# A change to a kernel

A Trainium2 kernel in raw Bass. Each change is traced through the code before it is run; then its result is given, and at the end why.

## The inputs

From the reference program:

~~~python
D_MODEL = 1024
BATCH = 1
SEQ = 512
DEPTH = 1
MLA_HEADS = 4
QK_NOPE_DIM = 64
QK_ROPE_DIM = 32
V_HEAD_DIM = 64
Q_RANK = D_MODEL // 4
KV_RANK = D_MODEL // 8
ROPE_BASE = 10000.0
Q_BLOCK = 128
SG_GROUPS = 4
SG_WIDTH = D_MODEL // 4
SG_CHUNK = 128
CONV_WIDTH = D_MODEL // 4
CONV_K = 3
POOL_WINDOWS = (2, 4, 8, 16)
POOL_WIDTH = D_MODEL // 4
POOL_GROUP = POOL_WIDTH // 4
N_BRANCH = 4
D_FF = 4 * D_MODEL
EPS = 1e-6
N_IN = Q_RANK + KV_RANK + QK_ROPE_DIM + 2 * SG_WIDTH + 3 * CONV_WIDTH + POOL_WIDTH + N_BRANCH * D_MODEL
_first_inputs = first_inputs
_narrow_inputs = first_inputs
N_HEADS_ATTN = 8
HEAD_DIM_ATTN = 64
V_DIM_ATTN = 2 * HEAD_DIM_ATTN
ATTN_WIDTH = N_HEADS_ATTN * V_DIM_ATTN
SSM_WIDTH = D_MODEL
SSM_HEADDIM = 64
N_HEADS_SSM = SSM_WIDTH // SSM_HEADDIM
SSM_GROUPS = 4
SSM_HEADS_PER_GROUP = N_HEADS_SSM // SSM_GROUPS
SSM_STATE = 128
CONV_WIDTH_2 = 5
CONV_CH = SSM_WIDTH + 2 * SSM_GROUPS * SSM_STATE
CHUNK = 128
D_MIX = ATTN_WIDTH + SSM_WIDTH
def setup_inputs(seed=0):
    out = dict(first_inputs(seed))
    for name, value in second_inputs(seed + 1).items():
        if name != "x":
            out[name + "_2"] = value
    for name, value in third_inputs(seed + 2).items():
        if name != "x":
            out[name + "_3"] = value
    return out
def setup_inputs(seed=0):
    import zlib
    import numpy as np
    out = dict(_drawn_inputs(seed))
    spreads = {}
    factors = {'cmp_pe_v_3': 4.774, 'ln1_g_3': 2.701, 'moe_b_group_3': 7.665}
    for name, (base, spread) in spreads.items():
        noise = np.random.default_rng([zlib.crc32(name.encode()), seed]).standard_normal(out[name].shape)
        drawn = base * np.exp(spread * noise) if base else spread * noise
        out[name] = __import__('jax').numpy.asarray(drawn.astype(out[name].dtype))
    for name, factor in factors.items():
        out[name] = (out[name] * factor).astype(out[name].dtype)
    return out
~~~

## The kernel

This version passes the check below. Parts that the changes do not touch are left out, as marked.

~~~python
import math
from contextlib import ExitStack
import numpy as np
import concourse.bass as bass
from concourse import mybir
F32 = mybir.dt.float32
I32 = mybir.dt.int32
U32 = mybir.dt.uint32
ALU = mybir.AluOpType
ACT = mybir.ActivationFunctionType
AX = mybir.AxisListType
P = 128
S = 512
D = 1024
NT = S // P
KD = D // P
# ... lines 17 to 20 left out
    def __init__(self, sem):
        self.sem, self.base, self.sent = sem, 0, 0
    def up(self, by=1):
        self.sent += by
        return by
    def at(self, n):
        return self.base + n
class Stage:
    def __init__(self, c, late=False):
        self.c, self.late, self.started = c, late, []
    def __enter__(self):
        return self
    def run(self, eng, program):
        if not (self.late and eng is self.c.nc.tensor):
            self.c.enter(eng)
        program(eng)
        self.started.append(eng)
    def tensor(self, program):
        self.run(self.c.nc.tensor, program)
    def vector(self, program):
        self.run(self.c.nc.vector, program)
    def scalar(self, program):
        self.run(self.c.nc.scalar, program)
    def gpsimd(self, program):
        self.run(self.c.nc.gpsimd, program)
    def sync(self, program):
        self.run(self.c.nc.sync, program)
    def __exit__(self, *failure):
        if failure[0]:
            return
        nc, c = self.c.nc, self.c
        for eng in (nc.tensor, nc.vector, nc.scalar, nc.gpsimd, nc.sync):
            if eng not in self.started:
                c.enter(eng)
            eng.drain().then_inc(c.stage_left.sem, 1)
        c.stages += 1
class Core:
    def __init__(self, nc, ctx):
        self.stage_left, self.stages = Signal(ctx.enter_context(nc.semaphore("stage_left"))), 0
        self.nc, self.ctx = nc, ctx
        self.signals = {}
        self.arena = ctx.enter_context(nc.sbuf_tensor("arena", [P, 12 * UNIT], F32))
        self.banks = [ctx.enter_context(nc.psum_tensor(f"bank{i}", [P, 512], F32)) for i in range(8)]
        self.chunks = []
        self.at = {}
        self.loaded = [Signal(ctx.enter_context(nc.semaphore(f"weights_loaded{i}"))) for i in range(RING)]
        self.arrived = {}
        self.freed = {}
        self.issued = 0
# ... lines 70 to 72 left out
    def sb(self, name, shape, dt=F32):
        return self.ctx.enter_context(self.nc.sbuf_tensor(name, shape, dt))
    def sig(self, name):
        if name not in self.signals:
            self.signals[name] = Signal(self.ctx.enter_context(self.nc.semaphore(name)))
        s = self.signals[name]
        s.base = s.sent
        return s
    def region(self, unit, off, *shape):
        n = int(np.prod(shape))
        v = self.arena[:, int(unit * UNIT) + off:int(unit * UNIT) + off + n]
        if len(shape) == 2:
            v = v.rearrange("p (a b) -> p a b", a=shape[0])
        if len(shape) == 3:
            v = v.rearrange("p (a b c) -> p a b c", a=shape[0], b=shape[1])
        return v
    def plan(self, key, *parts):
        self.at[key] = len(self.chunks)
# ... lines 91 to 114 left out
        count = 16 * sum(len(self.chunks[m][1]) for m in range(n % RING, n + 1, RING))
        eng.wait_ge(self.loaded[n % RING].sem, count)
        return self.slot(key)
    def release(self, key, sig):
        self.freed[self.at[key]] = (sig.sem, sig.sent)
# ... lines 120 to 158 left out
        def emptier(eng, who, between=None):
# ... lines 160 to 184 left out
    who, count = turn[-7 % len(turn)]
# ... lines 186 to 195 left out
        at = 0
# ... lines 197 to 219 left out
    squared, mean, root, done = (c.sig(x) for x in ("squares_summed", "mean_ready", "root_ready", "inverse_ready"))
# ... lines 221 to 242 left out
def to_features(c, source, dst, gain=None, width=D):
# ... lines 244 to 256 left out
def attention_by_features(c, units, batches, scale, probs, negated, numbers, causal, late=False):
    least, total, factor = (numbers[:, 8 * n:8 * n + 8] for n in range(3))
    of = lambda row, u: row[:, u % 8:u % 8 + 1]
    scores, lowest, exps, inverted, scaled, flipped, copied, mixed, finished, made = (c.sig(n) for n in (
        "scores_ready", "maximum_ready", "probs_ready", "inverse_ready", "probs_scaled", "probs_turned", "turned_copied",
        "mixed_ready", "output_written", "iota_made"))
# ... lines 263 to 288 left out
                    pe.wait_ge(finished.sem, finished.at(evacuations_before(batches[w // per]["room"])))
# ... lines 290 to 343 left out
def products_by_tile(c, pe, keys, hidden, tail, filled, ready, turned, source, follow=None, first_turned=(), freed=(),
                     route=None, last_input=None):
    total, k0 = hidden.shape[1], 0
    def add_chunk(k0, w, i, halves=(0, 1)):
        for half in halves:
# ... lines 349 to 353 left out
        signal, count = ready(i)
        pe.wait_ge(signal.sem, count)
        for half in range(2):
# ... lines 357 to 398 left out
def down_and_layer_norm(c, keys, hidden, gain_row, bias_row, rows, eps, tail=1,
                        meanwhile=None, follow=None, route=None):
# ... lines 401 to 506 left out
EPS1 = 1e-6
# ... lines 508 to 514 left out
    for half in range(2):
# ... lines 516 to 523 left out
def features_from(c, key, xT, dsts, empties=None):
    groups = []
    n = len(dsts)
    for j in range(n):
        w = c.slot(key)[0]
        pairs = [(w[:, k, j * P:(j + 1) * P], xT[:, k, :]) for k in range(xT.shape[1])]
# ... lines 530 to 532 left out
def tokens_from(c, key, xT, cols, dsts, empties=None, who=None, last=True):
    groups = []
    for i in range(NT):
        w = c.slot(key)[0]
        pairs = [(xT[:, k, i * P:(i + 1) * P], w[:, k, cols[0]:cols[1]]) for k in range(xT.shape[1])]
# ... lines 538 to 549 left out
class Sevens:
    ORDER = (1, 5, 6, 7, 2, 3, 4)
    AHEAD = (((0, 1), (0, 2), (1, 1), (0, 5), (1, 2)) + tuple((0, m) for m in (6, 7, 3, 4)) +
             tuple((1, m) for m in (5, 6, 7, 3, 4)))
    def __init__(self, c, steps, xT, combos, sums, parts, n_parts=4, follows=False):
        self.c, self.steps, self.follows = c, steps, follows
        tag = "next_" if follows else ""
        self.b = [xT[:, 4 * k:4 * k + 4, 256 * t:256 * t + 256] for k in range(2) for t in range(2)]
        room = c.region(*combos, 4 * 4, 256).rearrange("p (n k) t -> p n k t", n=4)
        self.t = [room[:, n] for n in range(4)]
        self.s1, self.s2, self.s4 = (c.region(sums[0], sums[1] + n * 1024, 4, 256) for n in range(3))
        self.parts = ([c.region(unit, at, 2, 256) for unit, at in parts] if len(parts) > 2 else
                      [c.region(parts[0], parts[1] + n * 512, 2, 256) for n in range(n_parts)])
        self.of_12, self.of_6, self.of_53, self.of_74, self.of_12_ahead = (
            c.banks[n][:, :].rearrange("p (m t) -> p m t", m=2) for n in range(5))
        self.first_ahead = c.spare[:, 0:512].rearrange("p (m t) -> p m t", m=2)
        self.product, self.summed, self.combined, self.first_copied, self.fifth_copied = (c.sig(tag + n) for n in (
            "product_done", "weights_summed", "activations_summed", "first_product_copied", "fifth_product_copied"))
        self.joined, self.joined_three, self.c11_done, self.c12_done, self.c21_done, self.c22_done = (
# ... lines 569 to 574 stand in the diff
        return self.follows and n == 1
    def sum_12(self, n):
        return self.of_12_ahead if self.is_ahead(n) else self.of_12
    def first_of(self, n):
        return self.first_ahead if self.is_ahead(n) else self.parts[0]
    def done(self, n, number):
        at = self.AHEAD.index((n, number)) if self.follows and n < 2 else 7 * n + self.ORDER.index(number)
        return self.product.at(at + 1)
    def a(self, n):
        return quarters(self.c.slot(self.steps[n][0]))
    def multiply(self, pe, w, x, bank, by_token, fresh):
        for m in range(2):
            cols = slice(m * P, (m + 1) * P)
            for k in range(4):
                lhsT, rhs = (x[:, k, cols], w[:, k, :]) if by_token else (w[:, k, cols], x[:, k, :])
                last = pe.matmul(bank[:, m, :], lhsT, rhs, start=fresh and m == 0 and k == 0, stop=k == 3,
                                 skip_group_check=True)
        last.then_inc(self.product.sem, self.product.up())
    def one(self, pe, n, number):
        key, by_token, kind, dsts = self.steps[n]
        a11, a12, a21, a22 = self.a(n)
        b11, b12, b21, b22 = self.b
        t1, t2, t3, t4 = self.t
        if number == 1:
            self.c.weights(pe, key)
            if n and not self.is_ahead(n):
                pe.wait_ge(self.c11_done.sem, self.c11_done.at(n))
# ... lines 602 to 635 left out
    def pe(self, pe, n, numbers=None):
        for number in numbers or self.ORDER:
            self.one(pe, n, number)
        self.c.release(self.steps[n][0], self.product)
    def sums(self, dve, n, number):
        a11, a12, a21, a22 = self.a(n)
# ... lines 642 to 647 left out
        elif number == 2:
            dve.wait_ge(self.summed.sem, self.summed.at(4 * n + 1))
            if n:
                dve.wait_ge(self.product.sem, self.done(n - 1, 6))
# ... lines 652 to 654 left out
        else:
            dve.wait_ge(self.summed.sem, self.summed.at(4 * n + 2))
            if n:
                dve.wait_ge(self.product.sem, self.done(n - 1, 3))
            last = dve.tensor_tensor(self.s4, a12, self.s2, ALU.subtract)
        last.then_inc(self.summed.sem, self.summed.up())
    def start(self, dve, turned=()):
        b11, b12, b21, b22 = self.b
        t1, t2, t3, t4 = self.t
        self.sums(dve, 0, 1)
        for signal, count in turned:
            dve.wait_ge(signal.sem, signal.at(count))
        dve.tensor_tensor(t1, b12, b11, ALU.subtract).then_inc(self.combined.sem, self.combined.up())
        self.sums(dve, 0, 2)
        dve.wait_ge(self.combined.sem, self.combined.at(1))
        dve.tensor_tensor(t2, b22, t1, ALU.subtract).then_inc(self.combined.sem, self.combined.up())
        self.sums(dve, 0, 3)
        dve.tensor_tensor(t3, b22, b12, ALU.subtract).then_inc(self.combined.sem, self.combined.up())
        self.sums(dve, 0, 4)
        dve.wait_ge(self.combined.sem, self.combined.at(2))
        dve.tensor_tensor(t4, b21, t2, ALU.subtract).then_inc(self.combined.sem, self.combined.up())
    def dve(self, dve, n):
        key, by_token, kind, dsts = self.steps[n]
        first, (fifth, both, three) = self.first_of(n), self.parts[1:4]
# ... lines 679 to 688 stand in the diff
            dve.wait_ge(self.c12_done.sem, self.c12_done.at(n))
            dve.wait_ge(self.c21_done.sem, self.c21_done.at(n))
        dve.tensor_tensor(both, first, self.of_6, ALU.add).then_inc(self.joined.sem, self.joined.up())
# ... lines 692 to 697 stand in the diff
            dve.wait_ge(self.c22_done.sem, self.c22_done.at(n))
        dve.tensor_tensor(three, both, self.of_74, ALU.add).then_inc(self.joined_three.sem, self.joined_three.up())
# ... lines 700 to 716 stand in the diff
            dve.tensor_tensor(dsts[1], dsts[1], c22, ALU.mult).then_inc(self.order.sem, self.order.up())
        if self.leaves and not more:
            self.left_at = self.done(n, 4)
            for s in (self.c11_done, self.c12_done, self.c22_done):
                dve.wait_ge(s.sem, s.at(n + 1))
        else:
            dve.wait_ge(self.product.sem, self.done(n, 4))
            dve.tensor_tensor(c21, both, self.of_74, ALU.add).then_inc(self.c21_done.sem, self.c21_done.up())
            if kind == "gated":
                dve.wait_ge(self.c11_done.sem, self.c11_done.at(n + 1))
                dve.wait_ge(self.c21_done.sem, self.c21_done.at(n + 1))
                dve.tensor_tensor(dsts[0], dsts[0], c21, ALU.mult).then_inc(self.order.sem, self.order.up())
            if not more:
# ... lines 730 to 732 left out
    def banks_left(self):
        return tuple((s.sem, s.sent) for s in (self.c11_done, self.c12_done, self.c22_done, self.joined))
    def close(self, dve, joined, closed):
# ... lines 736 to 738 left out
        dve.tensor_tensor(c21, self.parts[2], self.of_74, ALU.add).then_inc(joined.sem, joined.up())
        dve.wait_ge(joined.sem, joined.at(1))
# ... lines 741 to 745 left out
    def copy_first(self, act, n):
        act.wait_ge(self.product.sem, self.done(n, 1))
        act.activation(self.first_of(n), self.sum_12(n), ACT.Copy).then_inc(self.first_copied.sem, self.first_copied.up())
    def act(self, act, n):
        key, by_token, kind, dsts = self.steps[n]
        fifth = self.parts[1]
        if not self.follows or n > 1:
# ... lines 753 to 758 stand in the diff
        act.activation(fifth, self.of_53, ACT.Copy).then_inc(self.fifth_copied.sem, self.fifth_copied.up())
        def lower_right():
            act.wait_ge(self.c22_done.sem, self.c22_done.at(n + 1))
            self.finish(act, kind, 3, dsts[3], dsts[3], self.finished)
        if kind not in ("copied", "gated") and not self.between:
            lower_right()
        act.wait_ge(self.product.sem, self.done(n, 2))
        if self.weighed:
            act.wait_ge(self.weighed[0].sem, self.weighed[1])
        if self.held:
            self.held(act, n)
        if kind == "copied":
            act.activation(dsts[0], self.sum_12(n), ACT.Copy).then_inc(self.c11_done.sem, self.c11_done.up())
        elif kind == "gated":
            act.activation(dsts[0], self.sum_12(n), ACT.Silu).then_inc(self.c11_done.sem, self.c11_done.up())
# ... lines 774 to 789 left out
        elif kind in ("silu", "gelu"):
# ... lines 791 to 801 left out
class Follower:
    def __init__(self, c, steps, xT, combos, sums, parts, n_parts=4, tables=None, asides=None):
        self.sevens = Sevens(c, steps, xT, combos, sums, parts, n_parts, True)
        self.tables, self.asides = tables, asides or {}
    def pe_first(self, pe, turned):
        for signal, count in turned:
# ... lines 808 to 812 left out
        for signal, count in freed:
            pe.wait_ge(signal.sem, signal.at(count))
        for n, number in ((1, 1), (0, 5), (1, 2)):
# ... lines 816 to 820 left out
    def dve(self, dve, turned):
        self.sevens.start(dve, turned)
        for n in range(len(self.sevens.steps)):
            self.sevens.dve(dve, n)
            if n in self.asides:
                self.asides[n][0](dve)
    def act(self, act):
        self.sevens.copy_first(act, 1)
        for n in range(len(self.sevens.steps)):
            self.sevens.act(act, n)
            if n in self.asides:
                self.asides[n][1](act)
        if self.sevens.finished.sent > self.sevens.finished.base:
            act.wait_ge(self.sevens.finished.sem, self.sevens.finished.sent)
class RowSevens:
    ORDER = (1, 5, 6, 7, 2, 3, 4)
    ROUND = (1, 5, 6, 7, 3, 2, 4)
    def __init__(self, c, name, hidden, combos, sums, parts, rows):
        self.c, self.hidden, self.rows = c, hidden, rows
        self.one_half, self.closing, self.late = hidden.shape[1] <= KD, None, None
        total = hidden.shape[1]
        self.steps = [((name, half, k), k, n) for half in range(2) for k, n in chunks_of_rows(total)]
        self.per_half, self.last = len(self.steps) // 2, len(self.steps) - 1
        room = c.region(*combos, 8 * S).rearrange("p (g k m b q) -> p g b k m q", g=2, k=4, m=2, b=2)
# ... lines 845 to 848 left out
        room = c.region(*parts[0], 1024)
        self.first, self.both, self.three = (room[:, n * 256:n * 256 + 256] for n in range(3))
        self.both_three = room[:, 256:768]
        self.first_three = room.rearrange("p (a b) -> p a b", a=2)[:, :, 0:256]
        self.product, self.summed, self.combined, self.first_copied, self.fifth_copied = (c.sig(n) for n in (
            "product_done", "weights_summed", "activations_summed", "first_product_copied", "fifth_product_copied"))
        self.joined, self.joined_three, self.c11_done, self.c12_done, self.c21_done, self.c22_done, self.half_made = (
            c.sig(n) for n in ("two_products_joined", "three_products_joined", "c11_done", "c12_done", "c21_done",
                               "c22_done", "half_of_c12_done"))
# ... lines 858 to 865 left out
        half = n // self.per_half
# ... lines 867 to 874 left out
        bank = 3 * m + (self.ORDER.index(number) - 1) // 2
# ... lines 876 to 885 left out
        (a11, a12, a21, a22), (b11, b12, b21, b22), (t1, t2, t3, t4), (s1, s2, s4) = self.quarters(n)
        return {1: (a11, b11), 5: (s1, t1), 6: (s2, t2), 7: (a21, t3), 2: (a12, b21), 3: (s4, b22), 4: (a22, t4)}
    def wait_for_sums(self, pe, n, number):
        new_features = not self.one_half or n == 0
        if number in (5, 6, 7):
            pe.wait_ge(self.summed.sem, self.summed.at(4 * n + number - 4))
            if new_features:
                pe.wait_ge(self.combined.sem, self.combined.at(4 * n + number - 4))
        elif number == 3:
            pe.wait_ge(self.summed.sem, self.summed.at(4 * n + 4))
        elif number == 4 and new_features:
            pe.wait_ge(self.combined.sem, self.combined.at(4 * n + 4))
# ... lines 898 to 905 left out
        opening = n == self.per_half
# ... lines 907 to 912 left out
        for j, number in enumerate(self.ORDER):
# ... lines 914 to 947 left out
        (a11, a12, a21, a22), (b11, b12, b21, b22), (t1, t2, t3, t4), (s1, s2, s4) = self.quarters(n)
        product, summed, combined = self.product, self.summed, self.combined
# ... lines 950 to 957 left out
        if number in (2, 4):
# ... lines 959 to 973 left out
        first, fifth, both, three = self.parts
        pairs = self.rows[:, :, 0:512].rearrange("p (m u) n -> p u m n", u=2)
        c11, c12, c21, c22 = (pairs[:, 1 - t, :, 256 * f:256 * f + 256] for f in range(2) for t in range(2))
        done = 7 * (self.per_half - 1)
        product = self.product
# ... lines 979 to 1014 left out
    def act(self, act):
        first, fifth = self.parts[0:2]
        done = 7 * (self.per_half - 1)
        act.wait_ge(self.product.sem, self.product.at(done + 1))
        act.activation(first, self.bank(1), ACT.Copy).then_inc(self.first_copied.sem, self.first_copied.up())
        act.wait_ge(self.product.sem, self.product.at(done + 2))
        act.activation(fifth, self.bank(5), ACT.Copy).then_inc(self.fifth_copied.sem, self.fifth_copied.up())
# ... lines 1022 to 1031 left out
    def tiles(self, pe, ready, turned, source, copied, follow, halves_made, route=None):
# ... lines 1033 to 1064 left out
    first = total % KD or KD
# ... lines 1066 to 1068 left out
    for half in range(2):
        for k, n in chunks_of_rows(total):
            c.plan((name, half, k), w[:, k:k + n, half * 512:half * 512 + 512])
def sevens_and_layer_norm(c, name, hidden, gain_row, bias_row, rows, made, eps, follow, before=None,
                          sums=(5, 0), rest=((5, 3072), (5, 3584), (9, 2048), (9, 2560)), route=None,
                          closing=None, late=None):
# ... lines 1075 to 1081 left out
    sevens = RowSevens(c, name, hidden, (1, 0), sums, rest, made)
    sevens.closing, sevens.late = closing, closing[0].banks_left() if closing else late
# ... lines 1084 to 1103 left out
            def join(i):
                dve.scalar_tensor_tensor(out=x[:, i, 0:512], in0=x[:, i, 0:512], scalar=ALPHA, in1=made[:, i, 0:512],
                                         op0=ALU.mult, op1=ALU.add).then_inc(order.sem, order.up())
# ... lines 1107 to 1224 left out
def sevens_and_rms_norm(c, name, hidden, gain_row, rows, made, eps, follow, closing=None):
# ... lines 1226 to 1229 left out
    got, squared, mean, root, added, turned, emptied = (c.sig(n) for n in (
        "rows_loaded_scalar", "squares_summed", "mean_ready", "root_ready", "term_added", "rows_turned",
        "bank_emptied_by_scalar"))
    order, emptied_v = c.sig("vector_order"), c.sig("bank_emptied_by_vector")
    sevens = RowSevens(c, name, hidden, (1, 0), (5, 0), ((5, 3072), (5, 3584), (10, 3072), (10, 3584)), made)
    sevens.closing, sevens.late = closing, closing[0].banks_left() if closing else None
    with Stage(c, sevens.late is not None) as block:
# ... lines 1237 to 1259 left out
            def weigh(i, half):
                cols = slice(half * 512, half * 512 + 512)
                if i and half == 0:
                    dve.wait_ge(added.sem, added.at(i))
                dve.tensor_tensor(work[:, cols], made[:, i, cols], gain[:, cols], ALU.mult).then_inc(order.sem, order.up())
# ... lines 1265 to 1316 left out
        def _(act):
# ... lines 1318 to 1322 left out
            act.dma_start(gain, gain_row.partition_broadcast(P)).then_inc(got.sem, got.up(16))
# ... lines 1324 to 1328 left out
            for m in range(2):
# ... lines 1330 to 1333 left out
                for i in (2 * m, 2 * m + 1):
                    for s in (sevens.c11_done, sevens.c21_done) if i % 2 else (sevens.c12_done,):
# ... lines 1336 to 1342 left out
            follow.act(act)
# ... lines 1344 to 1350 stand in the diff
    gain, work, junk, next_gain = (rows[:, k, :] for k in (0, 1, 2, 7))
    got, squared, mean, root, added, squared2, mean2, root2, normed, turned, emptied = (c.sig(n) for n in (
        "rows_loaded_scalar", "squares_summed", "mean_ready", "root_ready", "term_added", "new_squares_summed",
        "variance_ready", "norm_root_ready", "normed", "rows_turned", "bank_emptied_by_scalar"))
# ... lines 1355 to 1362 stand in the diff
            sevens.tiles(pe, lambda i: (normed, normed.at(i + 1)), turned, source,
# ... lines 1364 to 1369 left out
        def _(dve):
            sevens.sums(dve, 0, 1)
            weigh_last(dve)
            dve.wait_ge(last_weighed.sem, last_weighed.at(1))
# ... lines 1374 to 1377 left out
            def weigh(i, half):
                cols = slice(half * 512, half * 512 + 512)
                if i and half == 0:
                    dve.wait_ge(added.sem, added.at(i))
                dve.tensor_tensor(work[:, cols], made[:, i, cols], gain[:, cols], ALU.mult).then_inc(order.sem, order.up())
# ... lines 1383 to 1501 left out
def setup_constants(c, a):
    nc = c.nc
    c.ident = c.sb("ident", [P, P])
    c.keep_le = c.sb("keep_le", [P, P])
# ... lines 1506 to 1511 stand in the diff
    names = [
# ... lines 1513 to 1520 left out
    for n, group in enumerate(names):
# ... lines 1522 to 1539 left out
    with Stage(c) as block:
        @block.gpsimd
        def _(pool):
# ... lines 1543 to 1548 left out
            pool.affine_select(out=c.ident[:, :], in_=c.ident[:, :], compare_op=ALU.not_equal, fill=1.0,
                                        base=0, pattern=[[-1, P]], channel_multiplier=1).then_inc(set_.sem, set_.up())
            pool.affine_select(out=c.keep_le[:, :], in_=c.keep_le[:, :], compare_op=ALU.is_ge, fill=NEG,
                                        base=0, pattern=[[-1, P]], channel_multiplier=1).then_inc(set_.sem, set_.up())
# ... lines 1553 to 1615 left out
        def _(pe):
            pe.wait_ge(set_.sem, set_.at(1))
            for n in range(2 * NT):
# ... lines 1619 to 1628 left out
                    last = pe.transpose(banks[n][:, j * P:(j + 1) * P], normed[:, i, (k + j) * P:(k + j + 1) * P],
                                        c.ident[:, :])
# ... lines 1631 to 1636 stand in the diff
    gating = c.region(7, 1664, NT, 512)
    convpool = c.region(6, 0, 8, S)
    branches = c.region(10, 0, 8, S)
# ... lines 1640 to 1710 left out
    with Stage(c) as block:
# ... lines 1712 to 1733 left out
        def _(act):
# ... lines 1735 to 1750 left out
            act.wait_ge(sevens.finished.sem, sevens.finished.sent)
# ... lines 1752 to 1757 left out
    local_branches_and_latents(c, latents, gating, convpool, branches, small_parts, (scaled.sem, scaled.at(2 * NT)))
    latent_attention(c, branches)
    wbr = c.region(8, 0, 8, D)
    landed = c.sig("branch_weights_landed")
    def branch_weights(sync):
        for b, n in enumerate(("w_br_mla", "w_br_sg", "w_br_conv", "w_br_pool")):
            sync.dma_start(wbr[:, 2 * b:2 * b + 2, :],
                           a[n][0].rearrange("(k p) n -> p k n", p=P)).then_inc(landed.sem, landed.up(16))
    merged = c.region(11, 0, 8, S)
    gate, term = c.region(6, 0, 4, S), c.region(6, 4 * S, 2, S)
    branch_done, weighed, added = (c.sig(n) for n in ("branch_done", "branch_weighed", "term_added"))
# ... lines 1769 to 1771 left out
    pairs = [(half, b) for half in range(2) for b in range(4)]
    steps = []
    for half, b in pairs:
# ... lines 1775 to 1795 stand in the diff
                if n:
                    sevens.weighed = (weighed, weighed.at(4 * n))
# ... lines 1798 to 1824 stand in the diff
            branch_weights(sync)
# ... lines 1826 to 1842 stand in the diff
    wukv = staticmethod(lambda c: c.region(8, 768, 512))
# ... lines 1844 to 2081 left out
AH, AHD, AVD = 8, 64, 128
# ... lines 2083 to 2412 left out
    def __init__(self, c, y, heads, eps, dst, gain):
        self.c, self.y, self.heads, self.eps, self.dst, self.gain = c, y, heads, eps, dst, gain
        self.inv, self.junk = c.small[:, 0:NT * heads], c.banks[7]
        self.squared, self.mean, self.root, self.inverted, self.scaled = (c.sig(n) for n in (
            "squares_summed", "mean_ready", "root_ready", "inverse_ready", "normed"))
# ... lines 2418 to 2456 left out
    def __init__(self, c, y, z, groups, eps, dst, gain):
        self.c, self.y, self.z, self.groups, self.eps, self.dst, self.gain = c, y, z, groups, eps, dst, gain
        self.inv, self.bank = c.small[:, 0:NT * groups], c.banks[7]
        self.gated, self.squared, self.mean, self.root, self.normed, self.turned, self.copied_v, self.copied_a = (
            c.sig(n) for n in ("rows_gated", "squares_summed", "mean_ready", "norm_root_ready", "rows_scaled",
                               "features_turned", "turned_copied_vector", "features_copied_scalar"))
        self.order = c.sig("vector_order_aside")
# ... lines 2464 to 2475 left out
    def pe(self, pe, j):
        if 4 <= j <= 12 and j != 5:
            n = (4, 6, 7, 8, 9, 10, 11, 12).index(j)
            self.turn(pe, n // 2, n % 2)
# ... lines 2480 to 2910 left out
NH, NHD, NG = 8, 64, 2
NCMP, CSTRIDE, CBLOCK = 31, 16, 32
# ... lines 2913 to 2936 left out
    def __init__(self, c, mem):
        self.c, self.mem = c, mem
        self.T, self.kT = c.region(6, 2048, 8, MEM), c.region(9, 2048, 8, MEM)
        self.turned, self.turns_copied = c.sig("features_turned"), c.sig("features_copied_scalar")
        self.made, self.copied = c.sig("memory_keys_made"), c.sig("memory_keys_copied")
# ... lines 2942 to 2985 left out
def third_mixers(c, a, down2_hidden, down2_left):
# ... lines 2987 to 3042 left out
    def add_places(dve, order):
        dve.wait_ge(c.signals["bank_emptied_by_vector"].sem, c.signals["bank_emptied_by_vector"].at(2))
        for n, (src, pe_name) in enumerate(((kC, "cmp_pe_k_3"), (vC, "cmp_pe_v_3"))):
            for g in range(NG):
                for m in range(2):
                    half = slice(m * 8, m * 8 + 8)
                    tokens = src[:, g, m * CSTRIDE:m * CSTRIDE + NCMP * CSTRIDE].rearrange(
# ... lines 3050 to 3068 left out
NCOL = 32
class Unit:
    def __init__(self, j, i, b):
        self.j, self.i, self.b = j, i, b
        self.wide = b > 0
        self.keys = (i + 1) * P if self.wide else P
        self.parts = 2 if self.wide else 1
def branch_attention(c, qT, keys, values, masks, gates, oT, gain, squares, memory, eps):
# ... lines 3077 to 3084 left out
    wides = [sum(u.wide for u in units[:t]) for t in range(N + 1)]
# ... lines 3086 to 3088 left out
    hidden, causal = masks
# ... lines 3090 to 3095 left out
    row = lambda numbers, t: numbers[:, 4 * (t % 8):4 * (t % 8) + (2 if units[t].wide else 4)]
    one = lambda numbers, t, a: numbers[:, 4 * (t % 8) + a:4 * (t % 8) + a + 1]
    scores, lowest, exps, flipped, copied_a, copied_v, mixed, inverted, weighted, scaled, finished, squared, added = (
        c.sig(n) for n in ("scores_ready", "maximum_ready", "probs_ready", "probs_turned", "turned_copied",
                           "turned_copied_vector", "mixed_ready", "inverse_ready", "ratio_ready", "probs_scaled",
                           "output_written", "output_squared", "squares_added"))
    masked, topped, summed = c.sig("mask_added"), c.sig("peak_ready"), c.sig("branches_weighed")
    def weights_of(t):
        u = units[t]
        return probs[t % 3][:, :, 0:u.keys] if u.wide else four(probs[t % 3][:, 0, 0:P])
    def copy_turned(eng, t, a):
        u = units[t]
        eng.wait_ge(flipped.sem, flipped.at(parts[t] + a + 1))
        if not u.wide:
            if shorts[t] >= NT:
                eng.wait_ge(mixed.sem, mixed.at(BATCHES + 1))
            return eng.activation(turned_short[:, u.i * P:(u.i + 1) * P], c.banks[4][:, 0:P], ACT.Copy)
# ... lines 3113 to 3117 left out
    with Stage(c) as block:
        @block.tensor
        def _(pe):
# ... lines 3121 to 3126 left out
            for t in range(N + 4):
                if t < N:
# ... lines 3129 to 3139 left out
                    else:
                        for h in range(4):
                            r = slice(h % 2 * NHD, (h % 2 + 1) * NHD)
                            last = pe.matmul(c.banks[2 * (t % 2) + h % 2][:, NCOL * (h // 2):NCOL * (h // 2 + 1)],
                                             qT[r, u.j + h // 2, tile], keys[0][r, u.j // 2, :], start=True, stop=True,
                                             skip_group_check=True)
# ... lines 3146 to 3354 left out
    def __init__(self, c, hq, hk, hf, lb, one_less):
        self.c, self.hq, self.hk, self.hf, self.lb, self.one_less = c, hq, hk, hf, lb, one_less
        self.q_first = c.region(1, 2048, HH, S)
        self.full, self.masks = c.region(11, 3200, 6, P), c.region(1, 768, 6, 32)
        self.blocks = c.region(11, 0, NT * HH, P)
# ... lines 3360 to 3631 left out
NE, NGR, EPG, FFE = 32, 4, 8, 512
# ... lines 3633 to 3635 left out
MAX_PAIRS = 32
# ... lines 3637 to 3715 left out
    def pe(self, pe, turned, emptied_v, emptied):
        if turned == NT - 2:
            pe.wait_ge(self.made.sem, self.made.at(9))
            pe.wait_ge(self.got.sem, self.got.at(64))
        for i in range(NT - 1) if turned == NT - 2 else (NT - 1,):
            pe.wait_ge(emptied_v.sem, emptied_v.at(i + 1))
            pe.wait_ge(emptied.sem, emptied.at(i + 1))
            for k in range(KD):
                last = pe.matmul(self.logits_bank(i), self.c.xT[:, k, i * P:(i + 1) * P], self.weights[:, k, :],
                                 start=i in (0, NT - 1) and k == 0, stop=k == KD - 1, skip_group_check=True)
            last.then_inc(self.routed.sem, self.routed.up())
        if turned == NT - 1:
            keep_clock(self.c, pe, self.c.banks[5], 6)
# ... lines 3729 to 3746 left out
    def act(self, act):
        act.wait_ge(self.ready.sem, self.ready.at(2))
        for i in range(NT):
            act.activation(self.scratch[:, i, :], self.logits[:, i, 0:NGR], ACT.Exp, bias=self.neg_top[:, i:i + 1],
                           accum_out=self.total[:, i:i + 1]).then_inc(self.powers.sem, self.powers.up())
            act.wait_ge(self.powers.sem, self.powers.sent)
        act.activation(self.weight[:, 1, :], self.weight[:, 1, :], ACT.Exp).then_inc(self.powers.sem, self.powers.up())
# ... lines 3754 to 3858 left out
    def weigh(self, dve, weighed):
        order, weight = self.order, self.weight
        dve.wait_ge(self.powers.sem, self.powers.at(NT + 1))
        dve.tensor_scalar(weight[:, 0, :], weight[:, 1, :], 1.0, None, ALU.add).then_inc(order.sem, order.up())
        dve.wait_ge(order.sem, order.sent)
        dve.tensor_tensor(weight[:, 0, :], weight[:, 0, :], self.total, ALU.mult).then_inc(order.sem, order.up())
        dve.wait_ge(order.sem, order.sent)
        dve.reciprocal(weight[:, 0, :], weight[:, 0, :]).then_inc(order.sem, order.up())
        dve.wait_ge(order.sem, order.sent)
        dve.tensor_tensor(weight[:, 1, :], weight[:, 0, :], weight[:, 1, :], ALU.mult).then_inc(weighed.sem, weighed.up())
# ... lines 3869 to 3957 left out
def expert_pairs(c, a, route, slots, number_slots, pair_tokens, by_slot, by_pair, result):
# ... lines 3959 to 3969 left out
    numbers = nc.dram_tensor("slots_and_weights", (P, 2 * 2 * NT), F32).ap()
# ... lines 3971 to 4441 left out
~~~

## The check

Each version is built for the chip and then run in the instruction-level simulator with its race detector on. The run must end, and the outputs must be finite and agree with the reference within bounds. A version can fail by a data race, a semaphore race, a deadlock, NaN or inf, wrong values, a read of memory that it has not written, or a refusal by the build. The simulator fills memory that was never written with NaN and refuses most reads of bytes that still belong to an earlier tile.

## Change 1, to the kernel above

~~~diff
--- before.py
+++ after.py
@@ -569,6 +569,7 @@
             c.sig(tag + n) for n in ("two_products_joined", "three_products_joined", "c11_done", "c12_done", "c21_done",
                                      "c22_done"))
         self.weighed, self.between, self.held, self.leaves, self.left_at = None, None, None, False, None
+        self.beside = None
         self.order, self.opened, self.finished = (c.sig(tag + n) for n in ("vector_order", "gates_open",
                                                                            "scalar_order"))
     def is_ahead(self, n):
@@ -679,10 +680,13 @@
         c12, c21, c22 = self.parts[4:7] if kind == "gated" else dsts[1:4]
         more = n + 1 < len(self.steps)
         between = self.between or (lambda dve, n, place: None)
+        beside = self.beside.dve if self.beside else (lambda dve, n, place: None)
         between(dve, n, 0)
+        beside(dve, n, 0)
         if more:
             self.sums(dve, n + 1, 1)
         between(dve, n, 1)
+        beside(dve, n, 1)
         dve.wait_ge(self.product.sem, self.done(n, 6))
         dve.wait_ge(self.first_copied.sem, self.first_copied.at(n + 1))
         if n:
@@ -692,6 +696,7 @@
         if more:
             self.sums(dve, n + 1, 2)
         between(dve, n, 2)
+        beside(dve, n, 2)
         dve.wait_ge(self.joined.sem, self.joined.at(n + 1))
         dve.wait_ge(self.product.sem, self.done(n, 7))
         if n:
@@ -700,17 +705,20 @@
         if more:
             self.sums(dve, n + 1, 3)
         between(dve, n, 3)
+        beside(dve, n, 3)
         dve.wait_ge(self.joined_three.sem, self.joined_three.at(n + 1))
         dve.wait_ge(self.fifth_copied.sem, self.fifth_copied.at(n + 1))
         if kind == "gated" and n:
             dve.wait_ge(self.order.sem, self.order.sent)
         dve.tensor_tensor(c22, three, fifth, ALU.add).then_inc(self.c22_done.sem, self.c22_done.up())
+        beside(dve, n, 4)
         dve.wait_ge(self.product.sem, self.done(n, 3))
         if kind == "gated" and n:
             dve.wait_ge(self.opened.sem, self.opened.at(n))
         dve.tensor_tensor(c12, both, self.of_53, ALU.add).then_inc(self.c12_done.sem, self.c12_done.up())
         if more:
             self.sums(dve, n + 1, 4)
+        beside(dve, n, 5)
         if kind == "gated":
             dve.wait_ge(self.opened.sem, self.opened.at(n + 1))
             dve.wait_ge(self.c22_done.sem, self.c22_done.at(n + 1))
@@ -753,6 +761,8 @@
             if n:
                 act.wait_ge(self.joined.sem, self.joined.at(n))
             self.copy_first(act, n)
+        if self.beside:
+            self.beside.act(act, n)
         act.wait_ge(self.product.sem, self.done(n, 5))
         if n:
             act.wait_ge(self.c22_done.sem, self.c22_done.at(n))
@@ -1344,7 +1354,7 @@
         @block.sync
         def _(sync):
             c.load_weights(sync)
-def sevens_and_two_norms(c, name, hidden, gain_row, next_gain_row, rows, made, eps, follow, opening):
+def sevens_and_two_norms(c, name, hidden, gain_row, next_gain_row, rows, made, eps, follow, opening, late):
     x, xT = c.x, c.xT
     n = c.norms
     parts, inv, inv2 = n[:, 64:72].rearrange("p (i a) -> p i a", i=NT), n[:, 72:76], n[:, 76:80]
@@ -1355,8 +1365,9 @@
     order, emptied_v = c.sig("vector_order"), c.sig("bank_emptied_by_vector")
     weigh_last, last_weighed = opening
     sevens = RowSevens(c, name, hidden, (1, 0), (5, 0), ((5, 3072), (5, 3584), (10, 0), (10, 512)), made)
+    sevens.late = late
     source = lambda i: rows[:, 3 + i, :]
-    with Stage(c) as block:
+    with Stage(c, True) as block:
         @block.tensor
         def _(pe):
             sevens.pe(pe, 0)
@@ -1506,6 +1517,7 @@
     c.ones = c.sb("ones", [P, P])
     c.small = c.sb("small", [P, 128])
     c.spare = c.sb("spare", [P, 2048])
+    c.more = c.sb("more", [P, 1024])
     c.norms = c.sb("norm_numbers", [P, 80])
     rows = [c.region(11, 0, 256)[:, n * P:(n + 1) * P] for n in range(2)]
     c.columns = [c.sb(f"columns{n}", [P, P]) for n in range(2)]
@@ -1631,6 +1643,140 @@
                 last.then_inc(turned.sem, turned.up())
             pe.wait_ge(emptied.sem, emptied.at(1))
             keep_clock(c, pe, banks[0], 6)
+class BranchSevens:
+    ORDER = Sevens.ORDER
+    def __init__(self, c, pairs, gates, weights, branches, gate, term, merged, landed, product, weighed, added):
+        self.c, self.pairs, self.gates, self.weights, self.branches = c, pairs, gates, weights, branches
+        self.gate, self.merged, self.landed, self.product = gate, merged, landed, product
+        self.weighed, self.added = weighed, added
+        self.terms = [term[:, n, :].rearrange("p (m t) -> p m t", m=2) for n in range(2)]
+        self.t1, self.t2, self.t3, self.s1, self.s2 = (c.spare[:, n * 256:n * 256 + 256] for n in range(5))
+        two = lambda room: room.rearrange("p (m t) -> p m t", m=2)
+        self.first = two(c.spare[:, 1280:1792])
+        self.both, self.three = two(c.more[:, 0:512]), two(c.more[:, 512:1024])
+        self.of_12, self.of_6, self.of_53, self.of_74 = (two(c.banks[n][:, :]) for n in range(4, 8))
+        self.summed, self.copied, self.joined = (c.sig(n) for n in ("next_weights_summed", "next_first_product_copied",
+                                                                    "next_two_products_joined"))
+        self.last_added = added
+    def a(self, n):
+        half, b = self.pairs[n]
+        return [self.weights[:, 2 * b + k, half * 512 + 256 * f:half * 512 + 256 * f + 256] for f in range(2)
+                for k in range(2)]
+    def b(self, n):
+        b = self.pairs[n][1]
+        return [self.branches[:, 2 * b + k, 256 * t:256 * t + 256] for k in range(2) for t in range(2)]
+    def done(self, n, number):
+        return self.product.at(7 * n + self.ORDER.index(number) + 1)
+    def wait_for_sums(self, eng, n, count):
+        eng.wait_ge(self.summed.sem, self.summed.at(8 * n + count))
+    def wait_for_joins(self, eng, n, count):
+        eng.wait_ge(self.joined.sem, self.joined.at(5 * n + count))
+    def pe(self, pe, n, number):
+        a11, a12, a21, a22 = self.a(n)
+        b11, b12, b21, b22 = self.b(n)
+        w, x, bank = {1: (a11, b11, self.of_12), 5: (self.s1, self.t1, self.of_53), 6: (self.s2, self.t2, self.of_6),
+                      7: (a21, self.t3, self.of_74), 2: (a12, b21, self.of_12), 3: (self.s2, b22, self.of_53),
+                      4: (a22, self.t2, self.of_74)}[number]
+        if number == 1:
+            if n == 0:
+                pe.wait_ge(self.landed.sem, self.landed.at(16 * 4))
+            else:
+                pe.wait_ge(self.weighed.sem, self.weighed.at(4 * n - 2))
+        elif number in (5, 6, 7):
+            self.wait_for_sums(pe, n, {5: 2, 6: 4, 7: 6}[number])
+            if n:
+                self.wait_for_joins(pe, n - 1, {5: 4, 6: 1, 7: 5}[number])
+        elif number == 2:
+            pe.wait_ge(self.copied.sem, self.copied.at(n + 1))
+        elif number == 3:
+            self.wait_for_sums(pe, n, 7)
+            self.wait_for_joins(pe, n, 3)
+        else:
+            self.wait_for_sums(pe, n, 8)
+            self.wait_for_joins(pe, n, 2)
+        for m in range(2):
+            last = pe.matmul(bank[:, m, :], w[:, m * P:(m + 1) * P], x, start=number in (1, 5, 6, 7) and m == 0, stop=True,
+                             skip_group_check=True)
+        last.then_inc(self.product.sem, self.product.up())
+    def act(self, act, n):
+        act.wait_ge(self.product.sem, self.done(n, 1))
+        if n:
+            act.wait_ge(self.weighed.sem, self.weighed.at(4 * n - 1))
+        act.activation(self.first, self.of_12, ACT.Copy).then_inc(self.copied.sem, self.copied.up())
+    def sum(self, dve, out, in0, in1, op):
+        dve.tensor_tensor(out, in0, in1, op).then_inc(self.summed.sem, self.summed.up())
+    def join(self, dve, out, in0, in1):
+        dve.tensor_tensor(out, in0, in1, ALU.add).then_inc(self.joined.sem, self.joined.up())
+    def dve(self, dve, n, place):
+        a11, a12, a21, a22 = self.a(n)
+        b11, b12, b21, b22 = self.b(n)
+        if place == 0:
+            if n:
+                self.lower_left(dve, n - 1)
+                dve.wait_ge(self.product.sem, self.done(n - 1, 4))
+            else:
+                dve.wait_ge(self.landed.sem, self.landed.at(16 * 4))
+            self.sum(dve, self.s1, a21, a22, ALU.add)
+            self.sum(dve, self.t1, b12, b11, ALU.subtract)
+        elif place == 1:
+            self.wait_for_sums(dve, n, 1)
+            self.sum(dve, self.s2, self.s1, a11, ALU.subtract)
+            self.wait_for_sums(dve, n, 2)
+            self.sum(dve, self.t2, b22, self.t1, ALU.subtract)
+            self.sum(dve, a21, a11, a21, ALU.subtract)
+            self.sum(dve, self.t3, b22, b12, ALU.subtract)
+        elif place == 2:
+            dve.wait_ge(self.product.sem, self.done(n, 6))
+            dve.wait_ge(self.copied.sem, self.copied.at(n + 1))
+            if n:
+                dve.wait_ge(self.weighed.sem, self.weighed.at(4 * n))
+            self.join(dve, self.both, self.first, self.of_6)
+            self.wait_for_sums(dve, n, 4)
+            self.sum(dve, self.s2, a12, self.s2, ALU.subtract)
+            self.sum(dve, self.t2, b21, self.t2, ALU.subtract)
+        elif place == 3:
+            dve.wait_ge(self.product.sem, self.done(n, 7))
+            self.wait_for_joins(dve, n, 1)
+            self.join(dve, self.three, self.both, self.of_74)
+            self.wait_for_joins(dve, n, 2)
+            self.join(dve, self.three, self.three, self.of_53)
+        elif place == 4:
+            dve.wait_ge(self.gates.finished.sem, self.gates.finished.at(7 * n + 2))
+            self.wait_for_joins(dve, n, 3)
+            self.weigh(dve, n, 3, self.three)
+            dve.wait_ge(self.gates.c11_done.sem, self.gates.c11_done.at(n + 1))
+            dve.wait_ge(self.product.sem, self.done(n, 2))
+            self.weigh(dve, n, 0, self.of_12)
+        else:
+            dve.wait_ge(self.product.sem, self.done(n, 3))
+            self.join(dve, self.first, self.both, self.of_53)
+            dve.wait_ge(self.gates.finished.sem, self.gates.finished.at(7 * n + 5))
+            self.wait_for_joins(dve, n, 4)
+            self.weigh(dve, n, 1, self.first)
+    def lower_left(self, dve, n):
+        dve.wait_ge(self.product.sem, self.done(n, 4))
+        self.join(dve, self.both, self.both, self.of_74)
+        dve.wait_ge(self.gates.finished.sem, self.gates.finished.at(7 * n + 7))
+        self.wait_for_joins(dve, n, 5)
+        self.weigh(dve, n, 2, self.both)
+    def weigh(self, dve, n, quarter, source):
+        (half, b), (f, t) = self.pairs[n], divmod(quarter, 2)
+        features, tokens = slice(half * 4 + 2 * f, half * 4 + 2 * f + 2), slice(256 * t, 256 * t + 256)
+        gate, dst = self.gate[:, 2 * f:2 * f + 2, tokens], self.merged[:, features, tokens]
+        weighed, added = self.weighed, self.added
+        if b and added.sent - added.base >= 2:
+            dve.wait_ge(added.sem, added.sent - 1)
+        out = self.terms[quarter % 2] if b else dst
+        dve.tensor_tensor(out, gate, source, ALU.mult).then_inc(weighed.sem, weighed.up())
+        if b:
+            dve.wait_ge(weighed.sem, weighed.sent)
+            dve.tensor_tensor(dst, dst, out, ALU.add).then_inc(added.sem, added.up())
+    def leave_last(self):
+        self.weighed, self.last_added = self.c.sig("branch_weighed"), self.c.sig("last_tile_normed")
+        self.added = self.last_added
+        return self.last_added
+    def weigh_last(self, dve):
+        self.lower_left(dve, len(self.pairs) - 1)
 def first_block(c, a):
     nc, x, xT = c.nc, c.x, c.xT
     latents = c.region(7, 0, NT, 416)
@@ -1775,21 +1921,17 @@
         dsts = feature_quarters(gate)
         steps.append((("gates", half, b), False, ("biased", (bias_of(half, b, 0), bias_of(half, b, 1))), dsts))
     sevens = Sevens(c, steps, xT, (5, 0), (6, 6 * S), (7, 2048))
+    small = BranchSevens(c, pairs, sevens, wbr, branches, gate, term, merged, landed, branch_done, weighed, added)
+    sevens.beside = small
     with Stage(c) as block:
         @block.tensor
         def _(pe):
-            for n, (half, b) in enumerate(pairs):
-                sevens.pe(pe, n)
-                if n == 0:
-                    pe.wait_ge(landed.sem, landed.at(16 * 4))
-                for j in range(4):
-                    m = (half * 4 + j) * P
-                    if n:
-                        pe.wait_ge(weighed.sem, weighed.at(4 * (n - 1) + j + 1))
-                    for k in range(2):
-                        last = pe.matmul(c.banks[4 + j][:, :], wbr[:, 2 * b + k, m:m + P], branches[:, 2 * b + k, :],
-                                         start=k == 0, stop=k == 1)
-                    last.then_inc(branch_done.sem, branch_done.up())
+            for n in range(len(pairs)):
+                for number in Sevens.ORDER:
+                    sevens.one(pe, n, number)
+                    if number == Sevens.ORDER[-1]:
+                        c.release(steps[n][0], sevens.product)
+                    small.pe(pe, n, number)
         @block.scalar
         def _(act):
             for n in range(len(pairs)):
@@ -1798,27 +1940,9 @@
                 sevens.act(act, n)
         @block.vector
         def _(dve):
-            def weigh(n, last=4):
-                half, b = pairs[n]
-                dve.wait_ge(sevens.finished.sem, sevens.finished.at(7 * (n + 1)))
-                dve.wait_ge(sevens.c11_done.sem, sevens.c11_done.at(n + 1))
-                for j in range(last):
-                    dve.wait_ge(branch_done.sem, branch_done.at(4 * n + j + 1))
-                    dst = merged[:, half * 4 + j, :]
-                    if b and added.sent - added.base >= 2:
-                        dve.wait_ge(added.sem, added.sent - 1)
-                    dve.tensor_tensor(term[:, j % 2, :] if b else dst, gate[:, j, :], c.banks[4 + j][:, :],
-                                      ALU.mult).then_inc(weighed.sem, weighed.up())
-                    if b:
-                        dve.wait_ge(weighed.sem, weighed.sent)
-                        dve.tensor_tensor(dst, dst, term[:, j % 2, :], ALU.add).then_inc(added.sem, added.up())
             sevens.start(dve)
             for n in range(len(pairs)):
-                if n:
-                    weigh(n - 1)
-                    dve.wait_ge(weighed.sem, weighed.at(4 * n))
                 sevens.dve(dve, n)
-            weigh(len(pairs) - 1, 3)
             dve.wait_ge(added.sem, added.sent)
         @block.sync
         def _(sync):
@@ -1826,17 +1950,12 @@
             c.load_weights(sync)
     hidden = c.region(6, 0, 32, S)
     steps = [(("ff1", n), False, "squared", feature_quarters(hidden[:, 4 * n:4 * n + 4, :])) for n in range(8)]
-    last_weighed, last_added = c.sig("branch_weighed"), c.sig("last_tile_normed")
-    def weigh_last(dve):
-        dve.tensor_tensor(term[:, 1, :], gate[:, 3, :], c.banks[7][:, :], ALU.mult).then_inc(last_weighed.sem,
-                                                                                          last_weighed.up())
-        dve.wait_ge(last_weighed.sem, last_weighed.at(1))
-        dve.tensor_tensor(merged[:, 7, :], merged[:, 7, :], term[:, 1, :], ALU.add).then_inc(last_added.sem,
-                                                                                            last_added.up())
+    gates_left = ((sevens.c11_done.sem, sevens.c11_done.sent), (added.sem, added.at(12)))
+    last_added = small.leave_last()
     follow = Follower(c, steps, xT, (5, 0), (10, 0), (11, 0))
     follow.sevens.leaves = True
     sevens_and_two_norms(c, "out1", merged, a["norm_mix_post"][0], a["norm_ffn_pre"][0], c.region(6, 0, 8, D),
-                         c.region(8, 0, NT, D), EPS1, follow, (weigh_last, last_added))
+                         c.region(8, 0, NT, D), EPS1, follow, (small.weigh_last, last_added), gates_left)
     return hidden, follow.sevens
 class Parts:
     wuq = staticmethod(lambda c: c.region(8, 0, 2, 384))
~~~

### Trace

1. Hunks in order.
 - `Sevens` gets `self.beside = None`.
 - `Sevens.dve` gets calls `beside(dve, n, 0..5)`.
 - `Sevens.act` gets `self.beside.act(act, n)` before the fifth copy.
 - `sevens_and_two_norms` takes `late`, sets `sevens.late`, and its Stage becomes late, so PE does not call `c.enter` at the stage's start.
 - `c.more` [P, 1024] F32, 4 KiB per partition.
 - `BranchSevens`: banks 4 to 7, `c.spare` 0:1792, `c.more`, `wbr`, `gate`, `term`, `merged`; semaphores `next_weights_summed`, `next_first_product_copied`, `next_two_products_joined`, plus `branch_done`, `branch_weighed`, `term_added`.
 - The gates stage interleaves both PE streams; the old `weigh` goes.
 - The last quarter goes through `small.weigh_last`, after `leave_last()` and after a `Follower` is built.

2. Is the algebra right? `a` gives a11, a12, a21, a22 by (f, k); `b` gives b11, b12, b21, b22 by (k, t). s1 = a21+a22, s2 = s1-a11, a21 := a11-a21, then s2 := a12-s2. t1 = b12-b11, t2 = b22-t1, t3 = b22-b12, then t2 := b21-t2. c11 = P1+P2 in bank 4; c12 = P1+P6+P5+P3; c22 = P1+P6+P7+P5; c21 = P1+P6+P7+P4, with P4's sign already turned. All four agree. The overwritten a21 belongs to one (half, b) only, so no later pair reads it.

3. PSUM start flags. Products 1, 5, 6, 7 start with m == 0 only. The Trainium skill's PSUM page says that such a first matmul clears the bits of the whole bank, so m = 1 overwrites. Products 2, 3, 4 then add. The values follow.

4. Sum counts, n = 0: place 0 gives 1, 2; place 1 gives 3 (s2), 4 (t2), 5 (a21), 6 (t3); place 2 gives 7, 8. PE waits 2, 4, 6, 7, 8 for products 5, 6, 7, 3, 4. s2 and t2 are overwritten after `self.done(n, 6)`. At n = 1, s1 and t1 are rewritten after `self.done(n - 1, 4)`, the last product of n = 0. The a21 write follows `wait_for_sums(dve, n, 1)`, so the read by s1 is over. Ordered.

5. Join counts per pair: 1 both, 2 three, 3 three again, 4 first, 5 both in `lower_left`. PE (1, 5) waits 4 of pair 0, where bank 6 has been read; (1, 6) waits 1; (1, 7) waits 5; (n, 3) waits 3; (n, 4) waits 2. Product 1 waits `4 * n - 2`: quarters are weighed as 3, 0, 1, 2, so for n = 1 count 2 is quarter 0, the reader of bank 4. ACT's write of `first` waits `4 * n - 1`, quarter 1, its last reader. Rewriting `both` waits `4 * n`. These hold for n = 3 and n = 7 alike.

6. Terms alternate 1, 0, 1, 0. The wait `added.sent - 1` leaves only the newest add open, which uses the other term. The accumulated `dst` was last added four adds earlier. Ordered.

7. Could the gates stage lock itself? At place 4, DVE waits for `finished` 7n+2 after it issued c22, which ACT's `lower_right` needs. ACT's new copy needs small product 1, whose wait is on weighs of pair n-1. PE (n, 7) needs join 5 of n-1, issued at place 0 of n. No cycle in the printed lines; the count 7 per pair is the one the removed `7 * (n + 1)` used, while its split inside a pair lies partly in left-out lines.

8. Late entry of PE into `out1`: `added.at(12)` covers merged features 0 to 3, three adding pairs of four quarters, and c11_done covers bank 0. Whether product 1 of `RowSevens` stays inside bank 0 and those features is in left-out lines. Products 5 on wait for `summed` from a DVE that entered the stage.

9. What of the last quarter? Joins issued in the gates stage: 5 for each of pairs 0 to 6 (four in the pair itself, the fifth at place 0 of the next) makes 35, and pair 7 makes 4 more: 39. With b0 the base when `small` was built, the semaphore's `sent` is b0+39.

10. After the stage, `small.leave_last()` calls `c.sig` on `branch_weighed` and `last_tile_normed`; `joined` is untouched there. Next `follow = Follower(c, steps, ...)` runs `Sevens(c, ..., n_parts, True)`, so `tag = "next_"`, and `self.joined` is `c.sig("next_two_products_joined")`. `sig` returns the cached `Signal` from `self.signals[name]` and executes `s.base = s.sent`. This is the very object in `small.joined`. Its base is now b0+39.

11. `sevens_and_two_norms` is called after that, and `Stage.run` calls each program at once, so `weigh_last(dve)` is traced with the new base. `lower_left(dve, 7)` first waits `done(7, 4)` on `branch_done`, whose base has not been moved: met. It issues the join, `joined.up()`, and the semaphore reaches b0+40. It waits for `gates.finished.at(56)`; `scalar_order` has a name apart from the follower's `next_scalar_order`, so that is met.

12. Then `self.wait_for_joins(dve, n, 5)` is `self.joined.at(5 * 7 + 5)` = b0+39+40 = b0+79, against a value of b0+40. Who else could raise it? Only `join` and `Sevens.dve`'s `both`/joined instruction increment this semaphore, both on DVE, and DVE stands at this wait in its own queue. The follower's joins come later in that same queue. Nothing meets the count.

13. Does any printed line restore the base? `leave_last` re-bases only weighed and added; `Signal.at` is `self.base + n`. The two other re-used names matter less: `summed` and `copied` of `small` are not waited on in `lower_left`.

14. Weighing: products, terms and banks in the gates stage hold, and the late PE entry rests on unseen lines. The certain fault on every schedule is DVE's wait for b0+79 at the start of `out1`'s stage. DVE then never issues the sums, PE stays before product 5, and the run cannot end. Forecast: a deadlock.

Verdict before the run: it deadlocks (chance of passing: 4 in 100).

### Result

The version deadlocked.

~~~text
DeadlockException: Deadlock detected!
simulate(): machine quiescent with 7 timeline(s) still parked — deadlock:
  Core 0: DVE waits for an instruction of its own.
  The program has branches, so an instruction said to be still to come may never run.
  Core 0: DVE is stuck at I-3676 (TensorTensor, kernel.py:1770): next_two_products_joined (Sem163) is 40 and must be >= 79. DVE I-3855 (TensorTensor, kernel.py:695) would add 1, but comes 102 instructions after this wait, on the same engine; 31 more instructions would add to it.
  Core 0: PE is stuck at I-2947 (EventSemaphore, just before kernel.py:912): weights_summed (Sem129) is 45 and must be >= 46. DVE I-3682 (TensorTensor, kernel.py:976) would add 1, but comes 3 instructions after I-3676, where DVE is stuck; 118 more instructions would add to it.
  Core 0: ACT is stuck at I-4061 (EventSemaphore, just before kernel.py:1459): c11_done (Sem135) is 11 and must be >= 12. DVE I-3705 (TensorTensor, kernel.py:998) would add 1, but comes 19 instructions after I-3676, where DVE is stuck; 23 more instructions would add to it.
  Core 0: SP is stuck at I-4307 (DMACopy, kernel.py:110): product_done (Sem128) is 79 and must be >= 84. PE I-2955 (Matmult, kernel.py:912) would add 1, but comes 8 instructions after I-2947, where PE is stuck; 249 more instructions would add to it.
  Core 0: PL is stuck at I-5791 (EventSemaphore, just before kernel.py:2246): stage_left (Sem100) is 26 and must be >= 30. SP I-4331 (Drain, just before kernel.py:110) would add 1, but comes 10 instructions after I-4307, where SP is stuck; 83 more instructions would add to it.
~~~

## Trying a fix

Steps 10 to 12 already name it: DVE has `next_two_products_joined` at 40 against 79, or 39 + 40. Keeping the old base alone would let join 40 satisfy the follower's `at(1)`; the last join needs a semaphore the follower does not count.

~~~diff
--- before.py
+++ after.py
@@ -1758,5 +1758,5 @@
         self.join(dve, self.both, self.both, self.of_74)
         dve.wait_ge(self.gates.finished.sem, self.gates.finished.at(7 * n + 7))
-        self.wait_for_joins(dve, n, 5)
+        dve.wait_ge(self.joined.sem, self.joined.sent)
         self.weigh(dve, n, 2, self.both)
     def weigh(self, dve, n, quarter, source):
@@ -1775,4 +1775,5 @@
         self.weighed, self.last_added = self.c.sig("branch_weighed"), self.c.sig("last_tile_normed")
         self.added = self.last_added
+        self.joined = self.weighed
         return self.last_added
     def weigh_last(self, dve):
~~~

Inside the gates stage `joined.sent` equals the old count. In `out1`, the join and the weigh take `branch_weighed` to base + 1 and base + 2, each followed by its own wait, and the follower's base of 39 stays exact. No semaphore or memory is added. The remaining risk is the late PE entry: its first products and banks lie in left-out lines, and the deadlock may have hidden a race there. Chance of passing: 80 in 100.

The patched version passed the check.

The pass confirms that DVE clears the last join and that the rest of the run ends correctly; the patched version was not run on a chip. The patch cures the fault. It adds no order, since `joined.sent` is the old count inside the gates stage, and gives up nothing of the change. Moving the last join to `branch_weighed` was not tested without the new wait. `small.summed` and `small.copied` share names with the follower too, but the work that `small` has left after the follower is built waits on neither.

## Why change 1 failed

In `sig`, every request for a cached name runs `s.base = s.sent`, and `at` adds to the base of the moment, so a count must be taken before the next request or from `sent`. Before the change, the last quarter used only signals requested for it, `last_weighed` and `last_added`, and their waits used base + 1. A chip would hang too, because DVE waits on an increment behind its own wait.

The trace in hindsight. Steps 9 to 12 decided it. Step 14 is false in "DVE then never issues the sums, PE stays before product 5": `sevens.sums(dve, 0, 1)` stands before `weigh_last(dve)`, so product 5's sum was issued. The message fits, with `product_done` at 79, likely 77 + 2, and `weights_summed` at 45 short of 46, so PE likely stopped before product 6. Step 6 is false for `b == 1` in "last added four adds earlier": there `dst` was last written by the multiplication of the `b == 0` pair, and the wait for `self.weighed.at(4 * n)` at place 2 orders it, so its conclusion stands.

Steps 7 and 8 rested partly on left-out lines. The first run shows that the gates stage was left and that PE had entered `out1`; which banks its first products used is in left-out lines. The patched version's pass supports the remaining ordering in the simulator only.

To carry over. Where signals are cached by name and each request moves the base, check whether code traced after a later request still calls `at` on the earlier holder's counts. Look first at work deferred out of one stage into the next.
